# A change to a kernel

A Trainium2 kernel in Tile. Each change is traced through the code before it is run; then its result is given, and at the end why.

## The inputs

From the reference program:

~~~python
D_MODEL = 1024
BATCH = 1
SEQ = 128
DEPTH = 2
DEC_BATCH = 1
DEC_SEQ = 512
PAST_LEN = 128
GRID_W = 64
HEAD_DIM = 64
EPS = 1e-6
NA_HEADS = 8
NA_WIDTH = NA_HEADS * HEAD_DIM
NA_KR = 8
NA_KC = 16
GLA_HEADS = 4
GLA_DK = 64
GLA_DV = 128
GLA_KW = GLA_HEADS * GLA_DK
GLA_VW = GLA_HEADS * GLA_DV
GLA_RANK = 16
GLA_GATE_NORM = 16.0
GLA_CHUNK = 64
GQA_HEADS = 16
GQA_KV_HEADS = 4
GQA_GROUP = GQA_HEADS // GQA_KV_HEADS
C_QW = GQA_HEADS * HEAD_DIM
C_KW = GQA_KV_HEADS * HEAD_DIM
C_IN = C_QW + 2 * C_KW
ROPE_THETA = 10000.0
ROPE_AXIS_DIM = HEAD_DIM // 2
Q_BLOCK = 128
D_FF = 2816
CONV_W = 3
N_AB = (DEPTH + 1) // 2
N_C = DEPTH // 2
AB_IN = 3 * NA_WIDTH + 2 * GLA_KW + 2 * GLA_VW + 2 * GLA_RANK
AB_OUT = NA_WIDTH + GLA_VW
kernel_name = "hybrid_na_gla_gqa_prefix_dit_step"
~~~

The reference program's inputs, by name, type and shape:

~~~text
x_prompt: float32 [1, 128, 1024]
x_sample: float32 [1, 512, 1024]
cache_na_k: float32 [1, 1, 8, 128, 64]
cache_na_v: float32 [1, 1, 8, 128, 64]
state_gla_fwd: float32 [1, 1, 4, 64, 128]
state_gla_bwd: float32 [1, 1, 4, 64, 128]
cache_gqa_k: float32 [1, 1, 4, 128, 64]
cache_gqa_v: float32 [1, 1, 4, 128, 64]
c: float32 [1, 1024]
c_ctx: float32 [1024]
ada_w: float32 [2, 1024, 6144]
ada_b: float32 [2, 6144]
norm_mix_g: float32 [2, 1024]
norm_ffn_g: float32 [2, 1024]
ab_w_in: float32 [1, 1024, 3104]
ab_w_out: float32 [1, 1024, 1024]
na_rpb: float32 [1, 8, 15, 31]
gla_w2_fwd: float32 [1, 16, 256]
gla_b2_fwd: float32 [1, 256]
gla_w2_bwd: float32 [1, 16, 256]
gla_b2_bwd: float32 [1, 256]
gla_norm_g: float32 [1, 512]
gqa_w_in: float32 [1, 1024, 1536]
gqa_w_out: float32 [1, 1024, 1024]
gqa_q_norm_g: float32 [1, 64]
gqa_k_norm_g: float32 [1, 64]
ffn_w_up: float32 [2, 1024, 5632]
ffn_conv_w: float32 [2, 3, 5632]
ffn_conv_b: float32 [2, 5632]
ffn_w_down: float32 [2, 2816, 1024]
final_norm_g: float32 [1024]
~~~

## The kernel

This version passes the check below. Parts that the changes do not touch are left out, as marked.

~~~python
from contextlib import ExitStack
import concourse.bass as bass
import concourse.tile as tile
from concourse import mybir
from concourse._compat import with_exitstack
F32 = mybir.dt.float32
F32R = mybir.dt.float32r
I32 = mybir.dt.int32
AF = mybir.ActivationFunctionType
ALU = mybir.AluOpType
AX = mybir.AxisListType
P = 128
D = 1024
KD = 8
LAT = 512
CTX = 128
NT = LAT + CTX
HN = NT // 2
W1 = 644
NF = 22
# ... lines 21 to 24 left out
def kernel_body(ctx: ExitStack, tc: tile.TileContext, a: dict, o: dict):
    nc = tc.nc
    PSUM = bass.MemoryType.PSUM
    cp = ctx.enter_context(tc.tile_pool(name="cp", bufs=1))
    wp = ctx.enter_context(tc.tile_pool(name="wp", bufs=3))
    sp = ctx.enter_context(tc.tile_pool(name="sp", bufs=2))
    hp = ctx.enter_context(tc.tile_pool(name="hp", bufs=KD))
    xp = ctx.enter_context(tc.tile_pool(name="xp", bufs=KD))
    np_ = ctx.enter_context(tc.tile_pool(name="np", bufs=3))
# ... lines 34 to 36 left out
    def T(name, tag, dt=F32, n=NT, bufs=None):
        return phase[0].tile([P, n], dt, tag=tag, name=name, bufs=bufs)
    def N(name, dt=F32):
        return np_.tile([P, NT], dt, tag="n", name=name)
    def X(name):
        return xp.tile([P, NT], F32, tag="x", name=name)
    def HL():
        return hp.tile([P, NT], F32R, tag="hh", name="hh"), hp.tile([P, NT], F32R, tag="hl", name="hl")
    def PS(name):
        return ps2.tile([P, 2, 512], F32, tag="ps", name=name)
    def P1(name, tag="p1"):
        return ps1.tile([P, 512], F32, tag=tag, name=name, bufs=2 if tag == "p1" else 1)
    class Banks:
        def __init__(self, kind):
            self.kind, self.two = kind, None
# ... lines 52 to 70 left out
    one1 = cp.tile([P, P], F32, tag="one1", name="one1")
    nc.vector.memset(one1, 1.0)
# ... lines 73 to 80 left out
    glag = const("glag", [P, 4])
    gqg = const("gqg", [P, 2])
    cw = const("cw", [P, 2, 2 * NF, 4])
    w2 = const("w2", [64, 2, 256])
    b2 = const("b2", [P, 2, 2])
    mask32 = const("mask32", [P, len(LEVELS), 32])
    def split(hi, lo, src):
        nc.scalar.copy(hi, src)
        nc.vector.tensor_tensor(lo, src, hi, ALU.subtract)
    def load(src, n=1024):
        w = wp.tile([P, 1024], F32, tag="ws", name="ws", bufs=NWS)
        nc.sync.dma_start(w[:, 0:n], src)
# ... lines 93 to 126 stand in the diff
        for c, w in enumerate(ws):
            ps = P1("mm")[:, 0:HN]
            for q, k in enumerate(order):
# ... lines 130 to 140 stand in the diff
        for c, src in enumerate(srcs):
            w = weights(src, n)
            banks = Banks(kinds[c % len(kinds)])
            for h in range(2):
                ps = banks(h)
                for q, k in enumerate(order):
                    step(ps, w, k, *H[k], h, q == 0, q == len(order) - 1)
                    yield
                with tc.high_priority(offset=EVAC):
                    done(first + c, h, ps)
                yield
    def run(gen):
        for _ in gen:
            pass
    class Fill:
        def __init__(self):
            self.queue, self.aside, self.defer = [], [], 0
        def add(self, gen):
            self.queue.append(gen)
        def first(self, gen):
            self.queue.insert(0, gen)
        def some(self, n, m=0):
            while m and self.aside:
                m -= 1
                if next(self.aside[0], self) is self:
                    self.aside.pop(0)
            while n and self.queue:
                with tc.high_priority(offset=-self.defer):
                    end = next(self.queue[0], self) is self
                if end:
                    self.queue.pop(0)
                else:
                    n -= 1
        def until(self, gen):
            while gen in self.queue:
                self.some(1)
        def all(self):
            while self.queue:
                self.some(1)
    mod = {}
    def wide(src, n=1024):
# ... lines 182 to 186 left out
        ps = P1("ada", name)
# ... lines 188 to 196 left out
    def new_mod(l, g):
        m = mod[l, g] = cp.tile([P, 2, KD], F32, tag=f"mod{l}{g}", name=f"mod{l}{g}")
        return m
    def modulation(g):
        m = new_mod(0, g)
        for k in range(KD):
            pt = spread_modulation(wide(a["ada_w0"][g - 2, k]), (g,), "p1")
            nc.vector.tensor_scalar_add(m[:, :, k], pt[:, 0:2], adab[:, 0, g, k:k + 1])
            yield
    def modulations(todo):
        sb = T("sb", "sb", n=2 * D, bufs=1)
        nc.sync.dma_start(sb, a["crow"].to_broadcast([P, 2 * D]))
        nc.scalar.activation(sb, sb, AF.Silu)
        for n, (l, g) in enumerate(todo):
            acc = sp.tile([P, KD, 3], F32, tag="adacc", name="adacc", bufs=2)
            for k in range(KD):
                w = wide(a["ada_wt"][n, k])
                junk = N("junk")
                for i, (b, e, v) in enumerate(((0, 512, 0), (512, 1024, 0), (0, 1024, 1))):
                    nc.vector.scalar_tensor_tensor(w if v else junk[:, 0:512], w[:, b:e], 1.0, sb[:, D * v + b:D * v + e], ALU.mult, ALU.mult,
                                                   accum_out=acc[:, k, i:i + 1])
                yield
            m = new_mod(l, g)
            nc.vector.tensor_tensor(m[:, 0, :], acc[:, :, 0], acc[:, :, 1], ALU.add)
            nc.vector.tensor_tensor(m[:, 0, :], m[:, 0, :], adab[:, l, g, :], ALU.add)
            nc.vector.tensor_tensor(m[:, 1, :], acc[:, :, 2], adab[:, l, g, :], ALU.add)
    def norm_scale(l, g, gi):
        s = cp.tile([P, 2, KD], F32, tag=f"A{l}{g}", name=f"A{l}{g}")
        gain = normg[:, gi:gi + 1, :].to_broadcast([P, 2, KD])
        nc.vector.scalar_tensor_tensor(s, mod[l, g], 1.0, gain, ALU.add, ALU.mult)
        return lambda v, k: s[:, v, k:k + 1], lambda v, k: mod[l, g - 1][:, v, k:k + 1]
    def first_modulation(k, w):
        pt = spread_modulation(w, (0, 1), "p1")
        m = cp.tile([P, 2, 2], F32, tag=f"fm{k}", name=f"fm{k}")
        nc.vector.tensor_tensor(m, pt[:, 0:4].rearrange("p (g v) -> p g v", g=2), adab[:, 0, 0:2, k:k + 1].to_broadcast([P, 2, 2]), ALU.add)
# ... lines 232 to 249 stand in the diff
    def spread(out_halves, r, rows):
        d = N("diag")
        diagonal(d[:, 0:NT], r, P)
        for h in range(2):
            nc.tensor.matmul(out_halves[rows, h, 0:HN], one1[:, rows], d[:, h * HN:(h + 1) * HN], start=True, stop=True)
    HALF = (slice(0, HN), slice(HN, NT))
    SEGS = (((0, HN, 0),), ((HN, LAT, 0), (LAT, NT, 1)))
    class Norm:
        def __init__(self, xs):
            self.xs, self.acc, self.last = xs, N("acc"), {}
        def add(self, k, hs):
            s = slice(HN * hs[0], HN * hs[-1] + HN)
            dst = self.acc if k == 0 else np_.tile([P, NT], F32, tag="nq", name="sq", bufs=2)
            nc.scalar.activation(dst[:, s], self.xs[k][:, s], AF.Square)
            if 0 < k < KD - 1:
                nc.vector.tensor_tensor(self.acc[:, s], self.acc[:, s], dst[:, s], ALU.add)
            if k == KD - 1:
                for h in hs:
                    self.last[h] = dst
        def rstd(self, h):
            ps = P1("ss", "po")
            for j in range(5):
                t = slice(HN * h + 64 * j, HN * h + 64 * j + 64)
# ... lines 273 to 313 stand in the diff
        G = {}
        groups = ((0, 8), (8, 15), (15, 22))
        def conv(dst, u, c):
            nc.vector.tensor_scalar(dst[:, 0:641], u[:, 1:642], cw[:, l, c, 1:2], cw[:, l, c, 3:4], ALU.mult, ALU.add)
            nc.vector.scalar_tensor_tensor(dst[:, 0:641], u[:, 0:641], cw[:, l, c, 0:1], dst[:, 0:641], ALU.mult, ALU.add)
            nc.vector.scalar_tensor_tensor(dst[:, 0:641], u[:, 2:643], cw[:, l, c, 2:3], dst[:, 0:641], ALU.mult, ALU.add)
        us = {}
        def up_done(c, h, ps):
            if h == 0:
                us[c] = u = T("u", "u", n=W1, bufs=4)
                nc.gpsimd.memset(u[:, 0:1], 0.0)
                nc.gpsimd.memset(u[:, 513:514], 0.0)
                nc.gpsimd.memset(u[:, 642:643], 0.0)
                nc.scalar.copy(u[:, 1:321], ps)
# ... lines 328 to 334 left out
            v, g = (T(n, "cv", n=W1, bufs=4) for n in ("val", "gate"))
# ... lines 336 to 338 left out
            hi, lo = T("ghi", "gh", F32R, bufs=NG), T("glo", "gl", F32R, bufs=NG)
            p = us[c - 1][:, 0:NT]
            nc.vector.tensor_tensor(p[:, 0:512], v[:, 0:512], g[:, 0:512], ALU.mult)
            nc.vector.tensor_tensor(p[:, 512:640], v[:, 513:641], g[:, 513:641], ALU.mult)
            split(hi, lo, p)
            G[j] = (hi, lo)
        kinds = ("ps", ("mm", "po"), "ps", ("p1", "p1"))
        srcs = [a["wu"][l, j + NF * g] for j in range(NF) for g in range(2)]
        side = modulations(todo) if todo else iter(())
        gate = lambda: mod[l, 5]
        def beside(done):
# ... lines 350 to 356 stand in the diff
        def parts(gi):
            f0, f1 = groups[gi]
            return [a["wd"][l, m, :, f0 * 128:f1 * 128] for m in range(KD)], {j - f0: G[j] for j in range(f0, f1)}, (f1 - f0) * 128
        H, make = modulator(xs, rs, mods)
        together(srcs[0:3], H, up_done, make)
        up(3, 16)
        for gi in (1, 2):
            f0, f1 = groups[gi]
            up(2 * f0, 2 * f0 + 4)
            ws, g, n = parts(gi - 1)
            run(products(ws, g, beside(lambda m, h, ps: residual(xs[m], ps, h, gate(), m)), kinds, n))
            up(2 * f0 + 4, 2 * f1)
        ws, g, n = parts(2)
        run(side)
        return into_norm(xs, gate(), lambda done: run(products(ws[0:KD - 3], g, done, kinds, n)), ws, g, n)
    def tokens_major(src, n, H, vs, tag, bufs=None):
        per = 512 // n
        for t in range(5):
            if t % per == 0:
                slot = T("v", tag, n=512, bufs=bufs)
            vs.append(slot[:, n * (t % per):n * (t % per) + n])
        for c in range(n // 256):
            ws = [weights(src[c, q], 1024, 256) for q in range(2)]
            for t in range(5):
                ps = P1("tm", ("mm", "po")[t % 2])[:, 0:256]
# ... lines 382 to 392 stand in the diff
                if t % 2:
                    nc.vector.tensor_copy(dst, ps)
                else:
                    nc.scalar.copy(dst, ps)
                yield
    def stack_q(x, tag, bufs):
        qs = []
        for e in range(2):
            q = T("q", tag, F32R, bufs=bufs)
            ph, pl = slice(64 * e, 64 * e + 64), slice(64 - 64 * e, 128 - 64 * e)
            nc.scalar.copy(q[ph], x[ph])
            nc.vector.tensor_tensor(q[pl], x[ph], q[ph], ALU.subtract)
            qs.append(q)
        return qs
    def by_blocks(x, h, ps):
        grid = x[:, 0:LAT].rearrange("p (b r i) -> p r b i", b=4, r=8)
        rows = lambda y: y.rearrange("p (r b i) -> p r b i", b=4, i=16)
        if h == 0:
            nc.scalar.mul(grid[:, 0:5], rows(ps), 0.125)
        else:
            nc.scalar.mul(grid[:, 5:8], rows(ps[:, 0:192]), 0.125)
            nc.scalar.mul(x[:, LAT:NT], ps[:, 192:320], 0.125)
    def C(name, dt=F32):
        return T(name, "c", dt, bufs=NC0)
    def layer0(H, raws):
        fill = Fill()
        fill.defer = D0
        stash = {}
        kg, qg = [], []
        def kq_done(c, h, ps):
            if h == 0:
                stash[c] = C("kqg")
                (kg if c < 2 else qg).append(stash[c])
            if c < 2:
                nc.scalar.copy(stash[c][:, HALF[h]], ps)
# ... lines 428 to 442 left out
        ps = PS("lr")
# ... lines 444 to 456 left out
        outs = [None] * 4
# ... lines 458 to 517 left out
        with tc.issue_after(last.ins):
            S, OT, att = {}, {}, {}
            def piece(kind, m):
# ... lines 521 to 528 left out
                elif kind == "o":
                    last = gla_out(m, qg[m], cum[m, 0], cum[m, 1], vg, att, S, OT, fill)
                else:
                    fill.first(nxt)
            for p in ORDER:
                piece(p[0], int(p[1]))
        fill.until(g_va)
        with tc.issue_after(last):
# ... lines 537 to 540 left out
        for b in range(4):
            c0 = (0, 8, 24, 32)[b]
            for t in range(2):
                v = T("vw", "v2", n=512)
# ... lines 545 to 549 left out
        vc = T("vc", "v2", n=512)
        nc.sync.dma_start(vc, a["na_vc"])
        kch, kcl = [], []
        for c in range(2):
            kc, x, y = N("kc")[:, 0:512], C("kch", F32R)[:, 0:512], C("kcl", F32R)[:, 0:512]
            nc.sync.dma_start(kc, a["na_kc"][:, 4 * c:4 * c + 4, :].rearrange("p h t -> p (h t)"))
            split(x, y, kc)
            kch.append(x.rearrange("p (h t) -> p h t", h=4))
            kcl.append(y.rearrange("p (h t) -> p h t", h=4))
        late = gla_finish(OT, rg, fill)
        with tc.issue_after(last.ins):
            fill.until(nxt)
            fill.defer = D1
            for m in range(4):
# ... lines 564 to 575 stand in the diff
        return ((0, slice(0, 64)), (1, slice(64, 128)))
    def expo(dst, src):
        return nc.scalar.activation(dst, src, AF.Exp, scale=1.0 / 16.0)
    def gla_scores(m, k, q, F, G, fill):
        def level(h):
            ea, eb = C("ea"), C("eb")
            v = lambda t: t[:, 0:NT].rearrange("p (n s u) -> p n s u", s=2, u=h)
            n = NT // (2 * h)
            fm_ = v(F)[:, :, 0, h - 1:h].to_broadcast([P, n, h])
            gm_ = v(G)[:, :, 1, 0:1].to_broadcast([P, n, h])
            nc.vector.tensor_tensor(v(ea)[:, :, 0, :], fm_, v(F)[:, :, 0, :], ALU.subtract)
            nc.vector.tensor_tensor(v(ea)[:, :, 1, :], gm_, v(G)[:, :, 1, :], ALU.subtract)
            nc.vector.tensor_tensor(v(eb)[:, :, 0, :], v(G)[:, :, 0, :], gm_, ALU.subtract)
            nc.vector.tensor_tensor(v(eb)[:, :, 1, :], v(F)[:, :, 1, :], fm_, ALU.subtract)
            expo(ea[:, 0:NT], ea[:, 0:NT])
            expo(eb[:, 0:NT], eb[:, 0:NT])
            nc.gpsimd.tensor_tensor(ea[:, 0:NT], ea[:, 0:NT], k[:, 0:NT], ALU.mult)
            nc.vector.tensor_tensor(eb[:, 0:NT], eb[:, 0:NT], q[:, 0:NT], ALU.mult)
# ... lines 594 to 596 left out
        for li, h in enumerate(LEVELS):
            A, B = (k, q) if h == 0 else level(h)
            ps = PS("lev")
            for t in range(5):
                for e in range(2):
                    pe = slice(64 * e, 64 * e + 64)
                    for j in range(4):
                        s = slice(128 * t + 32 * j, 128 * t + 32 * j + 32)
                        nc.tensor.matmul(ps[32 * j:32 * j + 32, e, 32 * t:32 * t + 32], A[pe, s], B[pe, s], start=True, stop=True)
            for e in range(2):
# ... lines 607 to 609 left out
                nc.vector.tensor_tensor(w[:, 160 * e:160 * e + 160].rearrange("p (t i) -> p t i", i=32), pv, mk, ALU.mult)
# ... lines 611 to 618 left out
        for e in range(2):
            pe = slice(64 * e, 64 * e + 64)
            for t in range(5):
                dst = big[:, e, 128 * t:128 * t + 128] if t < 4 else small[:, e, 0:128]
# ... lines 623 to 643 left out
    def gla_states(m, k, F, G, vg, S, fill):
        kd = {}
        dec = {}
        for d, c in ((0, F), (1, G)):
            x = C("kd")
            cvw = c[:, 0:NT].rearrange("p (t i) -> p t i", i=128)
            end = cvw[:, :, 127:128] if d == 0 else cvw[:, :, 0:1]
# ... lines 651 to 677 left out
    def gla_out(m, q, F, G, vg, att, S, OT, fill):
# ... lines 679 to 684 left out
        for e, pe in col_pairs():
            h = 2 * m + e
            ps = PS("go")
            for t in range(5):
                dst = ps[:, 0, 128 * t:128 * t + 128] if t < 4 else ps[:, 1, 0:128]
# ... lines 690 to 700 left out
    def gla_finish(OT, rg, fill):
        ps = P1("gss")
# ... lines 703 to 711 left out
        for h in range(4):
            rs = PS("grs")
# ... lines 714 to 720 left out
    def small(n):
        return sp.tile([P, 2], F32, tag=n, name=n, bufs=6)
    def pipeline(units, fill, rate):
        n = len(units)
        for i in range(n + 3):
            for lag, stage in ((0, "scores"), (0, "exps"), (2, "gather"), (2, "values"), (1, "norm"), (1, "turn")):
                if 0 <= i - lag < n and stage in units[i - lag]:
                    with tc.high_priority(offset=AHEAD):
                        units[i - lag][stage]()
                    fill.some(rate)
    def soft(u, n, axis, view, scale):
        def exps():
# ... lines 733 to 737 left out
            for i in range(n):
                kw = {} if scale is None else {"scale": scale[:, i:i + 1]}
                dst, src = (p[i], s[:, i]) if n > 1 else (halves(p[0]), s)
                nc.scalar.activation(dst, src, AF.Exp, bias=mx[:, i:i + 1], accum_out=sm[:, i:i + 1], **kw)
            u["sm"] = sm
        def norm():
# ... lines 744 to 750 left out
    def na_units(m, q, kk, kl, kch, kcl, vw, vc, vctx, ot):
        units = []
        def unit(bp, e, mates):
# ... lines 754 to 756 left out
            def scores():
                bias = T("bias", "v2", n=512).rearrange("p (b k) -> p b k", b=2)
# ... lines 759 to 783 left out
            def values():
                po = P1("napo", "po")
                for i in range(2):
                    b = 2 * bp + i
                    for t in range(3):
                        v = vw[b, t] if t < 2 else vc
                        for f in range(2):
                            hh = 2 * m + f
                            nc.tensor.matmul(po[64 * f:64 * f + 64, 128 * i:128 * i + 128], v[:, 64 * hh:64 * hh + 64],
                                             mates[f]["x"][i][:, 128 * t:128 * t + 128], start=(t == 0), stop=(t == 2))
                dst = ot[:, 0:LAT].rearrange("p (r b i) -> p b r i", b=4, i=16)
                nc.scalar.copy(dst[:, 2 * bp:2 * bp + 2], po[:, 0:256].rearrange("p (b r i) -> p b r i", b=2, i=16))
# ... lines 796 to 798 left out
            mates.append(u)
            return soft(u, 2, AX.X, lambda: [T("nap", "nap", n=384, bufs=3) for _ in range(2)], None)
# ... lines 801 to 803 left out
        units.append(context_unit(q, kk, [kl, kl], slice(LAT, NT), None, lambda e: vctx[:, 64 * (2 * m + e):64 * (2 * m + e) + 64], ot))
        return units
    def context_unit(q, kk, kl, ks, scale, vcol, ot):
        u = {}
        def scores():
            ps = PS("ctxs")
            for e in range(2):
                ph = slice(64 * e, 64 * e + 64)
                dst = ps[:, e, 0:128]
                nc.tensor.matmul(dst, q[e][:, LAT:NT], kk[e][:, ks], start=True, stop=False)
                nc.tensor.matmul(dst, q[e][ph, LAT:NT], kl[e][ph, ks], start=False, stop=True)
            u["s"] = ps[:, :, 0:128]
        def turn():
            u["pt"] = P1("ctxpt")
            for e in range(2):
                nc.tensor.transpose(u["pt"][:, 128 * e:128 * e + 128], u["p"][e], ident)
        def gather():
            u["x"] = T("ctxx", "ctxx", n=256, bufs=1)
            nc.scalar.copy(u["x"][:, 0:256], u["pt"][:, 0:256])
        def values():
            po = P1("ctxo", "po")
            for e in range(2):
                nc.tensor.matmul(po[64 * e:64 * e + 64, 0:128], vcol(e), u["x"][:, 128 * e:128 * e + 128], start=True, stop=True)
            nc.scalar.copy(ot[:, LAT:NT], po[:, 0:128])
        def view():
            t = T("ctxp", "ctxp", n=256, bufs=2)
# ... lines 830 to 845 stand in the diff
        cosT, sinT = (T(n, "rope", n=512, bufs=2) for n in ("cosT", "sinT"))
        nc.sync.dma_start(cosT[:, 0:LAT], a["rope"][0])
        nc.sync.dma_start(sinT[:, 0:LAT], a["rope"][1])
        rq = T("rq", "rq", n=100, bufs=1).rearrange("p (c n) -> p c n", c=10)
        stash = {}
        def head_pair(c, h, ps, gain):
            if h == 0:
                stash[c] = T("gx", "gt", bufs=5), T("gsq", "gt", bufs=5)
            x, sq = stash[c]
            nc.scalar.activation(x[:, HALF[h]], ps, AF.Copy, scale=gain)
            nc.scalar.activation(sq[:, HALF[h]], ps, AF.Square)
            if h == 0:
                return None
            st = P1("gst", "po")
            for t in range(5):
                nc.tensor.matmul(st[:, 2 * t:2 * t + 2], sq[:, 128 * t:128 * t + 128], blk64, start=True, stop=True)
            r = rq[:, c]
            inv_rms(r, st[:, 0:10], 10)
            y = T("gy", "gt", bufs=5)
            nc.vector.stream_shuffle(y[:, 0:LAT], x[:, 0:LAT], SWAP16)
            nc.vector.tensor_tensor(y[:, 0:LAT], y[:, 0:LAT], sinT[:, 0:LAT], ALU.mult)
            nc.gpsimd.tensor_tensor(x[:, 0:LAT], x[:, 0:LAT], cosT[:, 0:LAT], ALU.mult)
            nc.vector.tensor_tensor(x[:, 0:LAT], x[:, 0:LAT], y[:, 0:LAT], ALU.add)
            return x, r
        KK, KL, KX, KXL = [], [], [], []
        kx = N("gkx")[:, 0:512].rearrange("p (h t) -> p h t", h=4)
        kxh, kxl = (T(n, "gkx", F32R, n=512, bufs=2).rearrange("p (h t) -> p h t", h=4) for n in ("gxh", "gxl"))
        nc.sync.dma_start(kx, a["gqa_kc"])
        def k_done(c, h, ps):
# ... lines 875 to 878 left out
            rs = PS("krs")
# ... lines 880 to 899 left out
        qs = []
# ... lines 901 to 907 left out
        first = {}
# ... lines 909 to 920 left out
        outs = []
        outs = []
        def units_of(m, q, r):
            kv = m // 2
            ot = X("gao")
            outs.append(ot)
            units = []
            def unit(b, e, mates):
                u = {}
                ph = slice(64 * e, 64 * e + 64)
                s = slice(128 * b, 128 * b + 128)
                def scores():
                    ps = PS("gs")
                    for h in range(2):
                        hs = slice(HN * h, HN * h + HN)
                        nc.tensor.matmul(ps[:, h, 0:HN], q[e][:, s], KK[kv][:, hs], start=True, stop=False)
                        nc.tensor.matmul(ps[:, h, 0:HN], q[e][ph, s], KL[kv][ph, hs], start=False, stop=True)
                    u["s"] = ps[:, :, 0:HN]
                def turn():
                    u["pt"] = [P1("gpt") for _ in range(2)]
                    for t in range(5):
                        dst = u["pt"][0][:, 128 * t:128 * t + 128] if t < 2 else u["pt"][1][:, 128 * (t - 2):128 * (t - 2) + 128]
                        nc.tensor.transpose(dst, u["p"][0][:, 128 * t:128 * t + 128], ident)
                def gather():
                    u["x"] = y = T("gpy", "gpy", bufs=4)
                    nc.vector.tensor_copy(y[:, 0:256], u["pt"][0][:, 0:256])
                    nc.scalar.copy(y[:, 256:640], u["pt"][1][:, 0:384])
                def values():
                    po = P1("gpo", "po")
                    for t in range(5):
                        for f in range(2):
                            nc.tensor.matmul(po[64 * f:64 * f + 64, 0:128], vs[t][:, 64 * kv:64 * kv + 64],
                                             mates[f]["x"][:, 128 * t:128 * t + 128], start=(t == 0), stop=(t == 4))
                    nc.scalar.copy(ot[:, s], po[:, 0:128])
                u.update(scores=scores, turn=turn, gather=gather)
                if e:
                    u["values"] = values
                mates.append(u)
                return soft(u, 1, AX.XY, lambda: [T("gp", "gp", bufs=3)], r[:, b, e:e + 1])
            for b in range(4):
                mates = []
                units += [unit(b, e, mates) for e in range(2)]
            units.append(context_unit(q, [KX[kv]] * 2, [KXL[kv]] * 2, slice(0, CTX), r[:, 4, :],
                                      lambda e: v[4][:, 64 * kv:64 * kv + 64], ot))
            return units
        def project(m):
# ... lines 967 to 978 stand in the diff
        xs = []
        for k in range(KD):
            x = X("x")
            nc.sync.dma_start(x, src[k])
            xs.append(x)
        return xs
    def scoped(name, fn):
        with tc.tile_pool(name=name, bufs=NV2) as phase[0]:
            return fn()
    raws = []
    def begin():
        xs = load_x(a["xT"])
        norm = Norm(xs)
        for k in range(KD):
            norm.add(k, (0, 1))
        rs = [norm.rstd(h) for h in range(2)]
        H = {k: HL() for k in range(KD)}
        ws = []
        for k in range(KD):
            w = T("aw", "aw", n=2048, bufs=KD)
            nc.sync.dma_start(w, a["ada_w01"][k])
            ws.append(w)
# ... lines 1001 to 1028 stand in the diff
        for h in range(2):
            for k in range(KD):
                if k % 2 == 0:
                    t = N("y")
                y = t[:, HN * (k % 2):HN * (k % 2) + HN]
                nc.vector.scalar_tensor_tensor(y, xs[k][:, HALF[h]], normg[:, 4, k:k + 1], rs[h], ALU.mult, ALU.mult)
                nc.sync.dma_start(o["y"][k][:, HALF[h]], y)
    else:
        for k in range(KD):
            nc.sync.dma_start(o["y"][k], xs[k])
LATER = ((0, 5),) + tuple((1, g) for g in range(6))
RNA = 2
RGQA = 1
EVAC = 200
D0 = 0
D1 = 30
D2 = 100
RG1 = 6
RG2 = 6
RLEV = 6
ROFF = 12
RST = 8
ROUT = 6
RFIN = 4
SLEV = 2
SOFF = 4
SALL = 1
# ... lines 1056 to 1061 stand in the diff
NWH = 3
NG = 10
NV2 = 13
def arrange(i):
    import numpy as np
    f = np.float32
    ar = {k: np.asarray(v) for k, v in i.items()}
    def fm(v):
        return v.reshape(-1, P).T
    def chunks(w, cols):
        k = w.shape[0] // P
        return np.stack([w[:, c:c + P].reshape(k, P, P).transpose(1, 0, 2).reshape(P, k * P) for c in cols])
# ... lines 1074 to 1077 left out
    x = np.concatenate([ar["x_sample"][0], ar["x_prompt"][0]], 0)
    d["xT"] = x.T.reshape(KD, P, NT)
    d["cvec"] = np.stack([fm(ar["c"][0]), fm(ar["c_ctx"])], 1)
    d["ident"] = np.eye(P, dtype=f)
# ... lines 1082 to 1085 left out
    d["ada_wt"] = np.stack([aw[l, :, :, g].transpose(2, 3, 0, 1).reshape(KD, P, D) for l, g in LATER])
    d["crow"] = np.concatenate([ar["c"][0], ar["c_ctx"]])[None]
    q = np.arange(P)
    d["sel"] = np.stack([q % 32 == v for v in range(2)], 1).astype(f)
    d["normg"] = np.stack([fm(v) for v in (ar["norm_mix_g"][0], ar["norm_ffn_g"][0], ar["norm_mix_g"][1], ar["norm_ffn_g"][1], ar["final_norm_g"])], 1)
    d["glag"] = fm(ar["gla_norm_g"][0])
    g2 = lambda v: np.concatenate([v, v])
    d["gqg"] = np.stack([g2(ar["gqa_q_norm_g"][0]), g2(ar["gqa_k_norm_g"][0])], 1)
    d["cw"] = np.concatenate([ar["ffn_conv_w"], ar["ffn_conv_b"][:, None]], 1).reshape(2, 4, 2 * NF, P).transpose(3, 0, 2, 1)
    w2 = np.zeros((64, 2, 256), f)
# ... lines 1096 to 1119 left out
    bias = np.full((8, P, 3, 256), -1e30, f)
    for n, (b, c0) in enumerate(((0, 0), (1, 8), (3, 32))):
        qc, kc = 16 * b + qi, c0 + kj
        cs = np.clip(qc - 8, 0, 48)
# ... lines 1124 to 1166 left out
~~~

## The check

Each version is built for the chip and then run in the instruction-level simulator with its race detector on. The run must end, and the outputs must be finite and agree with the reference within bounds. A version can fail by a data race, a semaphore race, a deadlock, NaN or inf, wrong values, a read of memory that it has not written, or a refusal by the build. The simulator fills memory that was never written with NaN and refuses most reads of bytes that still belong to an earlier tile. Tile gives a tile its slot at its first write; tiles of one tag take their slots in the order in which the code first writes them, while other ready work may be reordered; a deadlock over slots is found when the kernel is built.

## Change 1, to the kernel above

~~~diff
--- before.py
+++ after.py
@@ -93,34 +93,39 @@
         return w[:, 0:n]
     def weights(src, n=1024, m=128, raw=None):
         w = load(src, n) if raw is None else raw
-        hi = wp.tile([P, 1024], F32R, tag="wh", name="wh", bufs=NWH)
-        lo = wp.tile([P, 1024], F32R, tag="wl", name="wl", bufs=NWH)
-        split(hi[:, 0:n], lo[:, 0:n], w)
-        return (
-            hi[:, 0:n].rearrange("p (k m) -> p k m", m=m),
-            lo[:, 0:n].rearrange("p (k m) -> p k m", m=m),
-        )
+        pieces = []
+        for b in range(0, n, 512):
+            e = min(b + 512, n)
+            hi, lo = (wp.tile([P, 512], F32R, tag=t, name=t, bufs=2 * NWH) for t in ("wh", "wl"))
+            split(hi[:, 0:e - b], lo[:, 0:e - b], w[:, b:e])
+            pieces.append((hi, lo))
+        def part(k):
+            i, j = divmod(k * m, 512)
+            return [x[:, j:j + m] for x in pieces[i]]
+        return part
     def step(ps, w, k, hh, hl, h, start, stop):
-        whi, wlo = w
+        whi, wlo = w(k)
         s = slice(h * HN, h * HN + HN)
         for (x, y, st, sp_) in ((wlo, hh, start, False), (whi, hl, False, False), (whi, hh, False, stop)):
-            nc.tensor.matmul(ps, x[:, k, :], y[:, s], start=st, stop=sp_)
-    def together(srcs, H, done, make=None, raws=None):
-        ws = [weights(src, raw=r) for src, r in zip(srcs, raws or [None] * 3)]
+            nc.tensor.matmul(ps, x, y[:, s], start=st, stop=sp_)
+    def together(srcs, H, done, make=None, raws=None, n=1024):
+        ws = [weights(src, n, raw=r) for src, r in zip(srcs, raws or [None] * 3)]
         a, b = PS("mm"), PS("mm")
         ps = {(c, h): (a, b)[h][:, c, 0:HN] if c < 2 else P1("mm")[:, 0:HN] for c in range(3) for h in range(2)}
         for hs in ((0,), (1,)) if make else ((0, 1),):
             for h in hs:
                 if make:
-                    make(h)
+                    with tc.high_priority(offset=PMOD):
+                        make(h)
             order = list(H)
-            for q, k in enumerate(order):
+            for cs in TOG[bool(make)][hs[-1]]:
+                for q, k in enumerate(order):
+                    for h in hs:
+                        for c in cs:
+                            step(ps[c, h], ws[c], k, *H[k], h, q == 0, q == len(order) - 1)
                 for h in hs:
-                    for c, w in enumerate(ws):
-                        step(ps[c, h], w, k, *H[k], h, q == 0, q == len(order) - 1)
-            for h in hs:
-                for c in range(3):
-                    done(c, h, ps[c, h])
+                    for c in cs:
+                        done(c, h, ps[c, h])
     def finish(srcs, H, done, between, n=1024, first=0):
         ws = [weights(src, n) for src in srcs]
         order = list(H)
@@ -130,11 +135,10 @@
                 step(ps, w, k, *H[k], 0, q == 0, q == len(order) - 1)
             done(first + c, 0, ps)
         between()
-        pss = [P1("mm")[:, 0:HN], P1("mm")[:, 0:HN], PS("mm")[:, 0, 0:HN]]
-        for q, k in enumerate(order):
-            for ps, w in zip(pss, ws):
+        for c, w in enumerate(ws):
+            ps = P1("mm")[:, 0:HN]
+            for q, k in enumerate(order):
                 step(ps, w, k, *H[k], 1, q == 0, q == len(order) - 1)
-        for c, ps in enumerate(pss):
             done(first + c, 1, ps)
     def products(srcs, H, done, kinds=(("mm", "mm"),), n=1024, first=0):
         order = list(H)
@@ -232,18 +236,19 @@
         s = cp.tile([P, 2], F32, tag=f"fs{k}", name=f"fs{k}")
         nc.vector.tensor_scalar(s, m[:, 1, :], 1.0, normg[:, 0, k:k + 1], ALU.add, ALU.mult)
         return lambda v, k: s[:, v:v + 1], lambda v, k: m[:, 0, v:v + 1]
-    def inv_rms(dst, src, n, rows=P):
+    def inv_rms(dst, src, n, rows=P, pool=False):
         x = sp.tile([P, 40], F32, tag="nx", name="nx", bufs=3)[0:rows, 0:n]
         y = sp.tile([P, 40], F32, tag="ny", name="ny", bufs=3)[0:rows, 0:n]
         t = sp.tile([P, 40], F32, tag="nt", name="nt", bufs=3)[0:rows, 0:n]
         xi, yi = x.bitcast(I32), y.bitcast(I32)
+        eng = nc.gpsimd if pool else nc.vector
         nc.vector.tensor_scalar_add(x, src, EPS)
         nc.vector.tensor_scalar(yi, xi, 1, None, ALU.logical_shift_right)
-        nc.vector.tensor_scalar(yi, yi, -1.0, 1597463007.0, ALU.mult, ALU.add)
+        eng.tensor_scalar(yi, yi, -1.0, 1597463007.0, ALU.mult, ALU.add)
         for i in range(3):
-            nc.vector.tensor_tensor(t, y, y, ALU.mult)
-            nc.vector.scalar_tensor_tensor(t, t, -0.5, x, ALU.mult, ALU.mult)
-            nc.vector.scalar_tensor_tensor(y if i < 2 else dst, t, 1.5, y, ALU.add, ALU.mult)
+            eng.tensor_tensor(t, y, y, ALU.mult)
+            eng.scalar_tensor_tensor(t, t, -0.5, x, ALU.mult, ALU.mult)
+            eng.scalar_tensor_tensor(y if i < 2 else dst, t, 1.5, y, ALU.add, ALU.mult)
     def diagonal(d, r, n):
         eye = ident[0:n, 0:n].rearrange("p (o i) -> p o i", o=1).to_broadcast([n, 5, n])
         nc.vector.tensor_tensor(d.rearrange("p (j i) -> p j i", j=5), eye, r.to_broadcast([n, 5, n]), ALU.mult)
@@ -273,41 +278,57 @@
                 nc.tensor.matmul(ps[0:64, 2 * j:2 * j + 2], self.acc[:, t], onesd, start=True, stop=False)
                 nc.tensor.matmul(ps[0:64, 2 * j:2 * j + 2], self.last[h][:, t], onesd, start=False, stop=True)
             r = sp.tile([P, 5, 2], F32, tag="r", name="r")[0:64]
-            inv_rms(r.rearrange("p a b -> p (a b)"), ps[0:64, 0:10], 10, 64)
             d = np_.tile([64, HN], F32, tag="nd", name="diag", bufs=1)
-            diagonal(d, r[:, :, 0:1], 64)
             out = P1("rstd", ("mm", "po")[h])[:, 0:HN]
-            nc.tensor.matmul(out, one1[0:64, :], d, start=True, stop=True)
+            with tc.high_priority(offset=PRS):
+                inv_rms(r.rearrange("p a b -> p (a b)"), ps[0:64, 0:10], 10, 64, PN)
+                diagonal(d, r[:, :, 0:1], 64)
+                nc.tensor.matmul(out, one1[0:64, :], d, start=True, stop=True)
             return out
-    def modulate(H, k, t, off, h, mods):
+    def modulate(H, k, t, x, r, h, mods):
         A, B = mods
-        for b, e, v in SEGS[h]:
-            seg = t[:, off + b - HN * h:off + e - HN * h]
-            nc.scalar.activation(seg, seg, AF.Identity, bias=B(v, k), scale=A(v, k))
-        split(H[k][0][:, HALF[h]], H[k][1][:, HALF[h]], t[:, off:off + HN])
+        hi, lo = H[k]
+        segs = [(slice(b, e), slice(b - HN * h, e - HN * h), v) for b, e, v in SEGS[h]]
+        for s, w, v in segs:
+            nc.vector.scalar_tensor_tensor(t[:, w], x[:, s], A(v, k), r[:, w], ALU.mult, ALU.mult)
+        for s, w, v in segs:
+            nc.scalar.activation(hi[:, s], t[:, w], AF.Identity, bias=B(v, k))
+        yield
+        for s, w, v in segs:
+            nc.vector.scalar_tensor_tensor(lo[:, s], t[:, w], B(v, k), hi[:, s], ALU.add, ALU.subtract)
     def modulator(xs, rs, mods):
         H = {k: HL() for k in range(KD)}
         def make(h):
-            for k in range(KD):
-                if k % 2 == 0:
-                    t = N("h")
-                off = HN * (k % 2)
-                nc.vector.tensor_tensor(t[:, off:off + HN], xs[k][:, HALF[h]], rs[h], ALU.mult)
-                modulate(H, k, t, off, h, mods)
+            with tc.manual_schedule(engines=MANUAL):
+                todo = []
+                for k in range(KD):
+                    if k % 2 == 0:
+                        t = N("h")
+                    m = modulate(H, k, t[:, HN * (k % 2):HN * (k % 2) + HN], xs[k], rs[h], h, mods)
+                    next(m)
+                    todo.append(m)
+                    if len(todo) > MLAG:
+                        run(todo.pop(0))
+                for m in todo:
+                    run(m)
         return H, make
-    def residual(x, ps, h, gate, m):
+    def residual(x, ps, h, gate, m, old=None):
+        old = x if old is None else old
         for b, e, v in SEGS[h]:
-            nc.vector.scalar_tensor_tensor(x[:, b:e], ps[:, b - HN * h:e - HN * h], gate[:, v, m:m + 1], x[:, b:e], ALU.mult, ALU.add)
-    def into_norm(xs, gate, begin, srcs, H, n=1024):
+            nc.vector.scalar_tensor_tensor(x[:, b:e], ps[:, b - HN * h:e - HN * h], gate[:, v, m:m + 1], old[:, b:e], ALU.mult, ALU.add)
+    def into_norm(xs, gate, begin, srcs, H, n=1024, olds=None):
         norm, rs = Norm(xs), []
         def done(m, h, ps):
-            residual(xs[m], ps, h, gate, m)
-            if m < KD - 3 and h == 1:
+            if h == 0 and xs[m] is None:
+                xs[m] = X("x")
+            residual(xs[m], ps, h, gate, m, olds and olds[m])
+            if m < first and h == 1:
                 norm.add(m, (0, 1))
-            elif m >= KD - 3:
+            elif m >= first:
                 norm.add(m, (h,))
+        first = KD - (6 if n == 512 else 3)
         begin(done)
-        finish(srcs[KD - 3:], H, done, lambda: rs.append(norm.rstd(0)), n, KD - 3)
+        finish(srcs[first:], H, done, lambda: rs.append(norm.rstd(0)), n, first)
         rs.append(norm.rstd(1))
         return rs
     def conv_ffn(l, xs, rs, mods, todo=()):
@@ -350,7 +371,8 @@
             def both(c, h, ps):
                 done(c, h, ps)
                 if h == 1:
-                    next(side, None)
+                    with tc.high_priority(offset=-PADA):
+                        next(side, None)
             return both
         def up(c0, c1):
             run(products(srcs[c0:c1], H, beside(up_done), kinds, first=c0))
@@ -382,11 +404,10 @@
                 s = slice(128 * t, 128 * t + 128)
                 for k in range(KD):
                     hh, hl = H[k]
-                    whi, wlo = ws[k // 4]
-                    i = k % 4
-                    nc.tensor.matmul(ps, hh[:, s], wlo[:, i, :], start=(k == 0), stop=False)
-                    nc.tensor.matmul(ps, hl[:, s], whi[:, i, :], start=False, stop=False)
-                    nc.tensor.matmul(ps, hh[:, s], whi[:, i, :], start=False, stop=(k == KD - 1))
+                    whi, wlo = ws[k // 4](k % 4)
+                    nc.tensor.matmul(ps, hh[:, s], wlo, start=(k == 0), stop=False)
+                    nc.tensor.matmul(ps, hl[:, s], whi, start=False, stop=False)
+                    nc.tensor.matmul(ps, hh[:, s], whi, start=False, stop=(k == KD - 1))
                     if k % 2:
                         yield
                 dst = vs[t][:, 256 * c:256 * c + 256]
@@ -564,12 +585,16 @@
                 nxt = qk(m + 1) if m < 3 else None
                 if nxt:
                     fill.first(nxt)
+                else:
+                    proj = OutProjection(a["w_abo"], 4, mod[0, 2])
+                    xs = load_x(a["xT"])
+                    fill.add(proj.begin([None] * 4 + late, xs))
                 q, kk, l = heads.pop(m)
                 outs[m] = C("nao")
                 pipeline(na_units(m, q, kk, l, kch, kcl, vw, vc, va[4], outs[m]), fill, RNA)
                 fill.until(nxt)
             fill.all()
-        return outs + late
+        return xs, proj.end(outs, xs)
     def rev(t):
         return t[:, ::-1]
     def col_pairs():
@@ -830,16 +855,23 @@
             return [t[:, 0:128], t[:, 128:256]]
         u.update(scores=scores, turn=turn, gather=gather, values=values)
         return soft(u, 2, AX.X, view, scale)
-    def out_projection(src, outs, xs, gate, order):
-        parts = {}
-        for k in order:
-            parts[k] = HL()
-            split(*parts[k], outs[k])
-        srcs = [src[m] for m in range(KD)]
-        def begin(done):
-            together(srcs[0:3], parts, done)
-            run(products(srcs[3:KD - 3], parts, done, (("mm", "po"), "ps"), first=3))
-        return into_norm(xs, gate, begin, srcs, parts)
+    class OutProjection:
+        def __init__(self, src, first, gate):
+            self.src, self.first, self.gate = src, first, gate
+        def half(self, f, outs):
+            parts = {}
+            for k in range(4):
+                parts[k] = HL()
+                split(*parts[k], outs[f + k])
+            return parts, [self.src[m][:, 128 * f:128 * f + 512] for m in range(KD)]
+        def begin(self, outs, xs):
+            parts, srcs = self.half(self.first, outs)
+            return products(srcs, parts, lambda m, h, ps: residual(xs[m], ps, h, self.gate, m), (("mm", "mm"),), 512)
+        def end(self, outs, xs, olds=None):
+            parts, srcs = self.half(4 - self.first, outs)
+            def begin(done):
+                run(products(srcs[0:2], parts, done, ("ps", "ps"), 512))
+            return into_norm(xs, self.gate, begin, srcs, parts, 512, olds)
     def layer1(xs, rs, mods):
         H, make = modulator(xs, rs, mods)
         fill = Fill()
@@ -967,12 +999,21 @@
             return products([a["w_gqa"][2 + m]], H, q_done, first=m)
         run(project(1))
         fill.defer = D2
+        proj = OutProjection(a["w_gqao"], 0, mod[1, 2])
         for m in range(8):
             if m < 6:
                 fill.add(project(m + 2))
-            pipeline(units_of(m, *qs[m]), fill, RGQA)
-            fill.all()
-        return outs
+            elif m == 6:
+                ys = [X("x") if i < 4 else T("x", "gt", bufs=5) for i in range(KD)]
+                g_out = proj.begin(outs, ys)
+                for i in range(KD):
+                    nc.sync.dma_start(ys[i], spill[i])
+                fill.add(g_out)
+            pipeline(units_of(m, *qs[m]), fill, RGQA if m < 6 else RG3)
+            if m != 6:
+                fill.all()
+        xs = ys[0:4] + [None] * 4
+        return xs, proj.end(outs, xs, ys)
     dp = ctx.enter_context(tc.tile_pool(name="dp", bufs=1, space=bass.MemoryType.DRAM))
     spill = dp.tile([KD, P, NT], F32, tag="spill", name="spill")
     def load_x(src):
@@ -1001,28 +1042,20 @@
             if k in (0, 2, 4):
                 raws.append(load(a["w_ab"][len(raws)]))
         for k in range(KD):
+            mods = first_modulation(k, ws[k])
+            t = N("h")
             for h in range(2):
-                nc.vector.tensor_tensor(xs[k][:, HALF[h]], xs[k][:, HALF[h]], rs[h], ALU.mult)
-        for k in range(KD):
-            mods = first_modulation(k, ws[k])
-            for h in range(2):
-                modulate(H, k, xs[k], HN * h, h, mods)
+                run(modulate(H, k, t[:, HN * h:HN * h + HN], xs[k], rs[h], h, mods))
         return H
     H = scoped("begin", begin)
-    def mix0():
-        outs = layer0(H, raws)
-        xs = load_x(a["xT"])
-        return xs, out_projection(a["w_abo"], outs, xs, mod[0, 2], list(range(4, 8)) + list(range(4)))
-    xs, rs = scoped("mix0", mix0)
+    xs, rs = scoped("mix0", lambda: layer0(H, raws))
     if STAGE >= 2:
         rs = scoped("ffn0", lambda: conv_ffn(0, xs, rs, norm_scale(0, 4, 1), LATER))
     if STAGE >= 3:
         def mix1():
             for k in range(KD):
                 nc.gpsimd.dma_start(spill[k], xs[k])
-            outs = layer1(xs, rs, norm_scale(1, 1, 2))
-            ys = load_x(spill)
-            return ys, out_projection(a["w_gqao"], outs, ys, mod[1, 2], list(range(KD)))
+            return layer1(xs, rs, norm_scale(1, 1, 2))
         xs, rs = scoped("mix1", mix1)
     if STAGE >= 4:
         rs = scoped("ffn1", lambda: conv_ffn(1, xs, rs, norm_scale(1, 4, 3)))
@@ -1056,6 +1089,14 @@
 ORDER = ("a0", "s0", "a1", "o0", "q0", "s1", "o1")
 GQAFILL = ((), (), ((1, 2),), ((1, 3),), ((1, 4),), ((1, 5),), (), ())
 STAGE = 4
+PN = True
+RG3 = 1
+MLAG = 1
+MANUAL = {mybir.EngineType.DVE}
+PMOD = 0
+PRS = 0
+PADA = 0
+TOG = {False: {1: ((0, 1), (2,))}, True: {0: ((0, 1), (2,)), 1: ((0, 1), (2,))}}
 NC0 = 16
 AHEAD = 300
 NWS = 2
~~~

### Trace

1. The diff, in order.
- `weights`: tags `wh`, `wl` become [P,512] tiles with `2 * NWH` slots; it returns `part(k)`.
- `step`, `tokens_major`: call `w(k)`.
- `together`: loops over `TOG` column groups; `finish`: second half one column at a time.
- `inv_rms`: may run its middle on GpSimd; `rstd` passes `PN`.
- `modulate`: a generator, three ops per segment, under `manual_schedule` on DVE.
- `residual`/`into_norm`: `olds`, late X tiles, 6 or 3 tail columns.
- `OutProjection`: two K halves, n=512; used in `layer0` at m=3 and in `layer1` at m=6.
- `begin`, `mix0`, `mix1`: rewired; new constants.

2. Weights. For n=1024, b=0 and 512 give two pieces; `part(k)` with m=128 gives k=3 → (0,384), k=4 → (1,0), k=7 → (1,384). With m=256, k=2 → (1,0), k=3 → (1,256). For n=896 the second piece holds 384 columns and k=6 → (1,256), ending at 384: written. For n=512 there is one piece and k is at most 3. Bytes per tag: 6×2048 = 3×4096, so no growth.

3. Is any holder over six pieces? `together` holds 3 weights × 2 = 6. `finish` with n=1024 or 896 holds 3×2 = 6; with n=512 it holds `KD - 2` = 6 columns × 1 piece = 6. Raw `ws` tiles are freed by the splits, so two slots suffice. `tokens_major` holds 2×2 = 4. This closes.

4. `together`. `P1("mm")` passes a name, so its tag is `p1` with two slots; the two c=2 accumulators take them. `a` and `b` give columns 0 and 1 a bank each. `TOG[False]` is indexed only by hs[-1]=1, `TOG[True]` by 0 and 1: all present. For one (c,h), start is at q=0 and stop at q=last, with no other group in its bank, so no `first_mm` clears another group's bits; the Trainium skill's PSUM page states that danger per bank and quadrant. `done` for h=0 still precedes h=1 for each c, and c=0 precedes c=1, which `up_done` needs.

5. `finish`. The second half takes one `p1` tile per column and calls `done` before the next. Two slots rotate. `rstd(0)` places its result in `mm` and sums in `po`; the `p1` columns do not touch either. `rstd(1)` puts `ss` and the result both in `po`; `out` gets its slot at the matmul, after `inv_rms` has read `ss`. No cycle.

6. GpSimd in `inv_rms`. The engine may not touch PSUM. The PSUM source `src` is read by `nc.vector.tensor_scalar_add(x, src, EPS)`, and the shift also stays on vector. GpSimd's operands are `x`, `y`, `t` in `sp` and `dst`, which in `rstd` is the SBUF tile `r`. Stale reads between Q7 cores? Every op keeps its partitions, so each core reads its own. The int operand is multiplied and added in fp32 on both engines, by the ordinary elementwise path. Whether the builder offers `scalar_tensor_tensor` on that engine has no deciding line printed; the operand placement itself is legal.

7. `modulate` values. Before: (x·r)·A+B, copied to hi, and lo = value − hi. Now t = (x·A)·r, hi = Identity(t+B) rounded to F32R, lo = (t+B)−hi. The error is a rounding. The vector op has `x` in SBUF and `r` in PSUM: one PSUM tensor input. Segments for h=1: s = 320:512 and 512:640, w = 0:192 and 192:320, inside the 320-wide `t`. `t` is fully written before `hi` and `lo` read it.

8. Lag. k=0: next(m0). k=1: next(m1), then m0's lo. k=2: new `t`, next(m2), m1's lo, after which tile 0 is free. k=6 takes the fourth `h` tile; by then tiles 0 and 1 are free. At k=7 m6 runs, then the tail loop runs m7. Could the fixed DVE order block a slot in tag `n`? At most two `h` tiles are live at once, out of 3 slots. Each DVE op depends only on earlier code, so program order is a valid order.

9. `begin`. It no longer scales `xs` in place; each k makes its own `N("h")` with halves 0:320 and 320:640. `mods` closures ignore the outer k, as in `first_modulation`. Everything is written before use.

10. `layer0`, m=3. `proj.begin` runs `half(4, ...)` at once: outs[4..7] = `late`, weight columns 512:1024. `end` uses f = 0, outs[0..3], columns 0:512. The halves sum to the full contraction. `hh`/`hl` have 8 slots, formerly H's. Does anything read H after these splits? `fill.until(nxt)` at m=2 has drained qk(3) and `fill.until(g_va)` stands earlier; `nxt` is None at m=3. The printed users of H are over, so the four splits get slots.

11. X slots there: `load_x` writes eight X tiles before the splits of `late`. If `late` sits in tag `x`, the last DMAs wait for these splits, which need no `xs`. Other ready work may go first, so no cycle. `mod[0, 2]` is looked up here, before `fill.all()`. Would the entry exist? The adding of `modulation(2)` is left out; three pipelines of 8 trips with rate 2 precede, and each `modulation` costs 8 yields. Not decided by printed lines, yet nothing shows it absent. If it is queued ahead of `proj.begin`, its writes precede the residuals.

12. `into_norm`, n=512. `first` = 2. Columns 0 and 1 go through `products` with "ps" and add both halves to the norm at h=1; k=0 writes `acc` directly. Columns 2 to 7 add (0,) before `rstd(0)` and (1,) after. k=7 fills `last[h]`. Complete for each half before its `rstd`.

13. `layer1`, m=6. Live X: gao0 to gao5, six slots. `proj.begin(outs, ys)` splits outs[0..3] first, freeing four. ys0 and ys1 take the two empty slots, ys2 and ys3 freed ones, gao6 and gao7 the other two: 4+4 = 8 exactly. The splits need H's slots; project(7) was added at m=5 and drained by `fill.all()`. ys4 to ys7 use four of five `gt` slots; `head_pair`, the user of `gt`, makes no more tiles after project(7).

14. The DMA from `spill` stands before any generator trip, so residuals read loaded `ys`. At m=7 `fill.all()` finishes g_out before `end`. `end` splits outs[4..7], freeing four X slots, and `done` creates `xs[m] = X("x")` for m=4..7 at h=0; `old[:, b:e]` is `ys[m]`, and each half is written before Norm reads that half. `xs` is one list object shared by Norm and the return, so late entries are seen. `parts` totals 4+4 = 8 HL.

15. After the phase, the `gt` copies are no longer needed, since residual results live in `xp`. In `conv_ffn` the new H waits for both halves' matmuls, all earlier in the code.

16. Weighing: the riskiest new access is the X and `hh` slot reuse at m=6, closed by `split(*parts[k], outs[f + k])` running inside `proj.begin` before the spill DMAs. Remaining uncertainty lies in unseen lines (the `modulation` queue, the GpSimd builder). No fault follows from the printed lines; the forecast is a pass.

Verdict before the run: it passes the check (chance of passing: 77 in 100).

### Result

The version was refused by the build.

~~~text
ValueError: I-179: Engine Pool is invalid for TensorScalarPtr instruction. Must be DVE. A scalar_tensor_tensor runs only on the Vector engine (DVE), and the compiler refuses the program. Use nc.vector.scalar_tensor_tensor
  line 1028, in scoped: return fn()
  line 1035, in begin: rs = [norm.rstd(h) for h in range(2)]
  line 284, in rstd: inv_rms(r.rearrange("p a b -> p (a b)"), ps[0:64, 0:10], 10, 64, PN)
  line 250, in inv_rms: eng.scalar_tensor_tensor(t, t, -0.5, x, ALU.mult, ALU.mult)
~~~

## Trying a fix

The build refuses a `scalar_tensor_tensor` issued from Pool, because that operation runs only on DVE. In `begin`, `norm.rstd(h)` calls `inv_rms` at line 284 with `PN`, which is True, so `eng` becomes `nc.gpsimd`. The Pool `tensor_scalar` and the Pool `tensor_tensor` are built first, then line 250, `eng.scalar_tensor_tensor(t, t, -0.5, x, ALU.mult, ALU.mult)`, stops the build. The change set this off by replacing `nc.vector` with `eng`; the next line would be refused likewise. A repair can compute y * (1.5 - 0.5 * x * y * y) on Pool with operations that it accepts. Moving both lines back to vector would also build, but would return most of the work that `pool` was meant to move. A branch keeps it on Pool and leaves the vector form unchanged. No other printed line issues this operation from Pool.

~~~diff
--- before.py
+++ after.py
@@ -248,6 +248,11 @@
         for i in range(3):
             eng.tensor_tensor(t, y, y, ALU.mult)
-            eng.scalar_tensor_tensor(t, t, -0.5, x, ALU.mult, ALU.mult)
-            eng.scalar_tensor_tensor(y if i < 2 else dst, t, 1.5, y, ALU.add, ALU.mult)
+            if pool:
+                eng.tensor_tensor(t, t, x, ALU.mult)
+                eng.tensor_scalar(t, t, -0.5, 1.5, ALU.mult, ALU.add)
+                eng.tensor_tensor(y if i < 2 else dst, t, y, ALU.mult)
+            else:
+                eng.scalar_tensor_tensor(t, t, -0.5, x, ALU.mult, ALU.mult)
+                eng.scalar_tensor_tensor(y if i < 2 else dst, t, 1.5, y, ALU.add, ALU.mult)
     def diagonal(d, r, n):
         eye = ident[0:n, 0:n].rearrange("p (o i) -> p o i", o=1).to_broadcast([n, 5, n])
~~~

The Pool branch uses only `tensor_tensor` and the two-immediate `tensor_scalar`, both of which the builder accepted before line 250. All operands lie in SBUF and keep their partitions, no tile is added, and three Newton steps leave only rounding differences. The build stopped early, so a later fault could still be hidden: the order under `manual_schedule`, the slots at `m == 6`, or the unseen queue of `modulation`. The trace found none there, so a pass is more likely. Chance of passing: 82 in 100.

The patched version passed the check.

The run confirms that Pool accepts this form and that the check finds no second fault behind the refusal; the patched version was not run on a chip. The patch cures the fault and adds no order beyond the data's own. It gives up the fused form on Pool: each step takes four instructions there in place of three. Sending only the two fused lines to `nc.vector` was another place to mend, and no run tested it.

## Why change 1 failed

An opcode has to be legal on the engine that issues it, whatever its operands are. The rule comes from the build's message. Before the change these lines were safe because `inv_rms` named `nc.vector` in each of them; the variable `eng` carried the opcodes to Pool together with the operands.

On a chip. The build refuses this version, so no program exists and nothing reaches a chip.

The trace in hindsight. Step 6 stopped short, and the forecast of a pass in step 16 was wrong. Step 6 asked whether the builder offers `scalar_tensor_tensor` on GpSimd, then left it as having "no deciding line printed", and step 16 counted it only as uncertainty. Memory placement, partitions and arithmetic were checked; the legality of the instruction on its engine stayed open.

The printed code carried a warning: before the change `inv_rms` ran wholly on `nc.vector`, and every printed `scalar_tensor_tensor` was issued there, while the printed Pool compute was `nc.gpsimd.tensor_tensor` and `nc.gpsimd.memset`. That does not prove the rule, but it made the opcode a new one for Pool, and `PN = True` was certain to reach it in `begin`. Such an exposure deserved more weight than 77 allowed.

Steps 3, 12 and 13 hold: six pieces per weight tag, `first` = 2, and the eight X slots that suffice from m = 6 on. The trace named no second fault, and the patched version showed none.

To carry over. When a change moves a block of vector ops to GpSimd through an engine variable, check each opcode by name for that engine as well as its operands; `scalar_tensor_tensor` is refused on Pool, while `tensor_tensor` and `tensor_scalar` were accepted here.
